# A change to a kernel

A Trainium2 kernel in Tile. Each change is traced through the code before it is run; then its result is given, and at the end why.

## The inputs

From the reference program:

~~~python
D_MODEL = 1024
BATCH = 1
SEQ = 256
DEPTH = 1
GRID_W = 64
CTX_LEN = 256
W_CONV = 1024
CONV_K = 31
W_LRU = 1024
LRU_HEADS = 8
LRU_HEAD_DIM = W_LRU // LRU_HEADS
LRU_CONV_K = 4
LRU_C = 8.0
N_GROUPS = 4
EXPERTS_PER_GROUP = 4
N_EXPERTS = N_GROUPS * EXPERTS_PER_GROUP
TOP_K_IN_GROUP = 2
D_EXPERT = 512
EPS = 1e-6
SPLITS = (W_CONV, 2 * W_CONV, 2 * W_CONV + W_LRU, 2 * W_CONV + 2 * W_LRU, 2 * W_CONV + 2 * W_LRU + D_MODEL)
REC0 = 2 * W_CONV + W_LRU
REC1 = 2 * W_CONV + 2 * W_LRU
IN_COLS = 2 * W_CONV + 2 * W_LRU + 2 * D_MODEL
kernel_name = "hybrid_conformer_rglru_hmoe_prefix_block"
~~~

The reference program's inputs, by name, type and shape:

~~~text
x: float32 [1, 256, 1024]
c: float32 [1, 1024]
ctx: float32 [1, 256, 1024]
c_ctx: float32 [1024]
w_ada: float32 [1, 1024, 6144]
b_ada: float32 [1, 6144]
g_mix: float32 [1, 1024]
w_in: float32 [1, 1024, 6144]
b_in: float32 [1, 6144]
conv_w: float32 [1, 31, 1024]
conv_b: float32 [1, 1024]
ln_g: float32 [1, 1024]
ln_b: float32 [1, 1024]
w_pa: float32 [1, 1024, 1024]
lru_conv_w: float32 [1, 4, 1024]
lru_conv_b: float32 [1, 1024]
w_r_f: float32 [1, 8, 128, 128]
b_r_f: float32 [1, 8, 128]
w_i_f: float32 [1, 8, 128, 128]
b_i_f: float32 [1, 8, 128]
lam_f: float32 [1, 1024]
w_r_b: float32 [1, 8, 128, 128]
b_r_b: float32 [1, 8, 128]
w_i_b: float32 [1, 8, 128, 128]
b_i_b: float32 [1, 8, 128]
lam_b: float32 [1, 1024]
w_pb: float32 [1, 1024, 1024]
w_o: float32 [1, 1024, 1024]
g_ffn: float32 [1, 1024]
w_grp: float32 [1, 1024, 4]
b_grp: float32 [1, 4]
w_er: float32 [1, 1024, 16]
b_er: float32 [1, 16]
w_gate: float32 [1, 16, 1024, 512]
w_up: float32 [1, 16, 1024, 512]
w_down: float32 [1, 16, 512, 1024]
g_final: float32 [1024]
~~~

## The kernel

This version passes the check below. Parts that the changes do not touch are left out, as marked.

~~~python
from contextlib import ExitStack
import concourse.bass as bass
import concourse.tile as tile
from concourse import mybir
from concourse._compat import with_exitstack
F32 = mybir.dt.float32
F32R = mybir.dt.float32r
BF = mybir.dt.bfloat16
I32 = mybir.dt.int32
AF = mybir.ActivationFunctionType
ALU = mybir.AluOpType
AX = mybir.AxisListType
PSUM = bass.MemoryType.PSUM
D = 1024
N = 256
NEXP = 16
FE = 512
EPS = 1e-6
XR0 = 3072
CAP = 64
STATIC = (8, 9, 10, 11)
NB = 15
NT = 7
NR = 4
NE = 8
L1, L2, L3, L4 = 5, 1, 3, 1
RANKS = (2, 4, 0, 8, 6)
LN2 = 0.6931471805599453
LN2_HI = 355.0 / 512.0
@with_exitstack
def hybrid_block(ctx: ExitStack, tc: tile.TileContext, a, out):
    nc = tc.nc
    V, S, P, T = nc.vector, nc.scalar, nc.gpsimd, nc.tensor
    dma, dma2, dma3 = nc.sync.dma_start, nc.scalar.dma_start, nc.gpsimd.dma_start
    in_order = [True]
    def io(ins):
        if in_order[0]:
            tc.keep_in_program_order(ins)
        return ins
    def pool(stack, name, side="left", **kw):
        return stack.enter_context(tc.tile_pool(name=name, bufs=1, side=side, **kw))
    cp = pool(ctx, "const")
    bp = pool(ctx, "big")
    wp = pool(ctx, "weights")
    front = ctx.enter_context(ExitStack())
    fp = pool(front, "front")
    ps = ctx.enter_context(tc.tile_pool(name="ps", bufs=1, space=PSUM))
    def big(shape, dt, name):
        return bp.tile(list(shape), dt, name=name, tag="b8", bufs=NB)
    def tmp(shape, dt=F32, name="t2"):
        return cp.tile(list(shape), dt, name=name, tag="t2", bufs=NT)
    def bank(tag, bufs, shape=(128, 512), dt=F32):
        return ps.tile(list(shape), dt, name=tag, tag=tag, bufs=bufs)
    def accum(i):
        return bank(("acca", "accb")[i % 2], 2)
    def misc(shape=(128, 512), dt=F32):
        return bank("misc", 2, shape, dt)
    def side_bank(shape=(128, 512)):
        return bank("side", 2, shape)
    def raw_tile(shape):
        return wp.tile(list(shape), F32, name="raw", tag="raw", bufs=NR)
    def bcast_rows(ap, n):
        return bass.AP(tensor=ap.tensor, offset=ap.offset, ap=[[0, 128], [1, n]])
    def after(ins, event):
        tc.add_manual_dep(ins.ins, event.ins.name,
                          mybir.DependencyInfo(mybir.DependencyClass.NoSync, mybir.DependencyReason.DATA),
                          reason="prefetch order")
    cc = cp.tile([128, 8, 2], F32, name="cc")
    io(dma(cc[:, :, 0], a["c"][0].rearrange("(p k) -> p k", k=8)))
    io(dma2(cc[:, :, 1], a["c_ctx"].rearrange("(p k) -> p k", k=8)))
    xt = big([128, 2, D], F32, "xt")
    xv = a["x"][0].rearrange("(b p) d -> p b d", p=128)
    io(dma(xt, xv))
    wada = a["w_ada"][0].rearrange("(p k) c -> p k c", k=8)
    jp = tmp([128, 128], I32, name="jp")
    io(P.iota(jp, pattern=[[1, 128]], base=0, channel_multiplier=-1))
    slots0 = cp.tile([128, 129], F32, name="slots0")
    io(P.iota(slots0, pattern=[[1, 129]], base=0, channel_multiplier=0,
           allow_small_or_imprecise_dtypes=True))
    slots = slots0[:, 1:129]
    ident = cp.tile([128, 128], F32, name="ident")
    io(V.tensor_scalar(ident, jp, 0.0, None, op0=ALU.is_equal))
    utri = cp.tile([128, 128], BF, name="utri")
    io(V.tensor_scalar(utri, jp, 0.0, None, op0=ALU.is_gt))
    onesb = cp.tile([128, 128], BF, name="onesb")
    io(V.memset(onesb, 1.0))
    tri4 = cp.tile([128, 4, 4], F32, name="tri4")
    io(V.tensor_tensor(tri4, slots0[:, 0:4, None].to_broadcast([128, 4, 4]),
                       slots0[:, None, 0:4].to_broadcast([128, 4, 4]), op=ALU.is_gt))
    inv = fp.tile([128, 128], F32, name="inv")
    io(V.memset(inv, 1.0 / D))
    bsel = fp.tile([44, 12], F32R, name="bsel")
    io(V.tensor_scalar(bsel, jp[0:44, 0:12], 0.0, None, op0=ALU.is_equal))
    io(V.tensor_scalar(bsel[32:44, :], jp[32:44, 32:44], 0.0, None, op0=ALU.is_equal))
    rsel = fp.tile([128, 4], F32, name="rsel")
    idh = ident.rearrange("p (h i r) -> p h i r", h=2, i=2)
    io(V.tensor_tensor(rsel.rearrange("p (i r) -> p i r", i=2), idh[:, 0, :, 0:2], idh[:, 1, :, 0:2], op=ALU.add))
    bhl = fp.tile([44, 512], F32R, name="bhl")
    io(V.tensor_scalar(bhl, slots0[0:44, 0:1].to_broadcast([44, 512]), 0.0, None, op0=ALU.mult))
    th = cp.tile([128, 8, 2], F32, name="th")
    io(S.activation(th, cc, AF.Tanh, scale=0.5))
    sc = fp.tile([128, 8, 32], F32, name="sc")
    io(V.memset(sc, 0.0))
    io(V.scalar_tensor_tensor(th, th, 1.0, cc, op0=ALU.add, op1=ALU.mult))
    io(V.tensor_scalar(sc[:, :, 0:2], th, 0.5, None, op0=ALU.mult))
    bada = a["b_ada"][0].rearrange("(g j c) -> g j c", j=4, c=512)
    adas = tc.dram_tile([2, 4, 512], F32, name="adas")
    def ada_group(g):
        arow = tmp([128, 512], name="arow")
        brow = tmp([128, 512], name="brow")
        for j in range(4):
            dma(brow[32 * j:32 * j + 1, :], bada[g, j:j + 1])
        pm = misc()
        for k in range(8):
            w = raw_tile([128, 2048])
            dma(w, wada[:, k, 2048 * g:2048 * g + 2048])
            for j in range(4):
                T.matmul(pm[32 * j:32 * j + 1, :], sc[:, k, 0:1], w[:, 512 * j:512 * j + 512],
                         start=(k == 0), stop=(k == 7))
            yield
        for j in range(4):
            o = arow[32 * j:32 * j + 1, :]
            V.tensor_tensor(o, pm[32 * j:32 * j + 1, :], brow[32 * j:32 * j + 1, :], op=ALU.add)
            dma(adas[g - 1, j:j + 1], o)
    side_work = []
    def step():
        while side_work:
            try:
                return next(side_work[0])
            except StopIteration:
                side_work.pop(0)
# ... lines 132 to 134 left out
    rows = big([128, 2, D], F32, "rows")
    VI, NV, small_loads = {}, 0, []
    brows = tmp([12, 512], name="brows")
    rows3 = rows[0:3, 1]
# ... lines 139 to 141 left out
    for name, ap in (("conv_w", a["conv_w"][0]), ("conv_b", a["conv_b"]), ("ln_g", a["ln_g"]),
# ... lines 143 to 148 left out
                     ("bib", a["b_i_b"].rearrange("l h d -> l (h d)"))):
        n = ap.shape[0]
        VI[name] = NV
        small_loads.append((rows[NV:NV + n, 0], ap))
        NV += n
    def some_small(n):
        for dst, src in small_loads[:n]:
            io(dma(dst, src))
        del small_loads[:n]
    def wload(src):
        raw = raw_tile((128, 4, 512))
        io(dma(raw, src))
        return raw
    for s4 in range(4):
        for i in range(2):
            wsc[s4, i] = big([128, 8, 256], F32, "wsc")
            io(dma(wsc[s4, i], wada[:, :, 1024 * i + 256 * s4:1024 * i + 256 * s4 + 256]))
            some_small(2)
        if s4 % 2:
# ... lines 168 to 170 left out
    def wload(src):
        raw = raw_tile((128, 4, 512))
        io(dma(raw, src))
        return raw
    MAGIC = 0x5F3759DF
    def rsqrt(m, shape, alloc, e=V):
        y = alloc(shape, "rsy")
        t = alloc(shape, "rst")
        h = alloc(shape, "rsh")
        io(e.tensor_scalar(y.bitcast(I32), m.bitcast(I32), 1, None, op0=ALU.logical_shift_right))
        io(e.tensor_scalar(y.bitcast(I32), y.bitcast(I32), -1, MAGIC, op0=ALU.mult, op1=ALU.add))
        io(e.tensor_scalar(h, m, -0.5, None, op0=ALU.mult))
        for _ in range(3):
            io(e.tensor_tensor(t, y, y, op=ALU.mult))
            io(e.tensor_tensor(t, t, h, op=ALU.mult))
            io(e.scalar_tensor_tensor(y, t, 1.5, y, op0=ALU.add, op1=ALU.mult))
        return y
    def row_rstd(ssq, name):
        m = cp.tile([128, 2], F32, name=name)
        io(V.tensor_scalar(m, ssq, EPS, None, op0=ALU.add))
        return rsqrt(m, [128, 2], lambda s, n: cp.tile(s, F32, name=name + n))
    xnT = [big([128, 4, 512], F32, f"xnT{i}") for i in range(2)]
    def norm_scaled(si, src):
        xn = big([128, 2, D], F32, "xn")
        ssq = cp.tile([128, 2], F32, name=f"ssq{si}")
        for b in range(2):
            io(S.activation(xn[:, b], src[:, b], AF.Square, scale=1.0 / 32.0, accum_out=ssq[:, b:b + 1]))
        rs = row_rstd(ssq, f"rm{si}")
        for b in range(2):
            io(S.activation(xn[:, b], src[:, b], AF.Copy, scale=rs[:, b:b + 1]))
        return xn
    def norm_turned(si, xn):
        for b in range(2):
            for h in range(2):
                pt = misc((128, 4, 128))
                for q in range(4):
                    t = 4 * h + q
                    io(T.transpose(pt[:, q, :], xn[:, b, 128 * t:128 * t + 128], ident))
                c0 = 256 * si + 128 * b
                io(V.tensor_copy(xnT[h][:, :, c0:c0 + 128], pt))
    xn_x = norm_scaled(1, xt)
    hxh, hxl = [], []
    for i in range(2):
        hxh.append(big([128, 4, 512], F32R, f"hxh{i}"))
        hxl.append(big([128, 4, 512], F32R, f"hxl{i}"))
    v3 = cp.tile([128, 8, 3], F32, name="v3")
    mod = cp.tile([128, 2, 2, 8], F32, name="mod")
    gsc = cp.tile([128, 2, 8], F32, name="gsc")
    def modulate(rr, c0, ts):
        hxs = {}
        for t in ts:
            hxs[t] = tmp([128, 256], name="hxt")
            io(V.tensor_scalar(hxs[t], xnT[t // 4][:, t % 4, c0:c0 + 256], gsc[:, rr, t:t + 1], mod[:, 0, rr, t:t + 1],
                               op0=ALU.mult, op1=ALU.add))
            io(S.activation(hxh[t // 4][:, t % 4, c0:c0 + 256], hxs[t], AF.Copy))
        for t in ts:
            hi, lo = (x[t // 4][:, t % 4, c0:c0 + 256] for x in (hxh, hxl))
            io((V if rr == 0 else P).tensor_tensor(lo, hxs[t], hi.bitcast(F32), op=ALU.subtract))
    def modulation_sums(s4):
        pm = misc((128, 256))
        for k in range(8):
            for i in range(2):
                r = 64 * (k % 2) + 32 * i
                io(T.matmul(pm[r:r + 32, :], sc[:, k], wsc[s4, i][:, k], start=(k < 2), stop=(k > 5)))
        return pm
    def modulation(s4, pm):
# ... lines 237 to 240 left out
        for q in range(2):
            io(T.matmul(pa[:, q].rearrange("p i r -> p (i r)"), arow[:, 128 * q:128 * q + 128], rsel,
                        start=True, stop=True))
        io(V.tensor_tensor(mod[:, :, :, ts], pa.rearrange("p q i r -> p i r q"),
                        v3[:, ts, 1:3].rearrange("p q i -> p i q")[:, :, None].to_broadcast([128, 2, 2, 2]), op=ALU.add))
        io(V.scalar_tensor_tensor(gsc[:, :, ts], mod[:, 1, :, ts], 1.0,
                               v3[:, None, ts, 0].to_broadcast([128, 2, 2]), op0=ALU.add, op1=ALU.mult))
        modulate(0, 256, (2 * s4, 2 * s4 + 1))
    lo_share = [2]
    def wsplit(raw):
        hi = wp.tile([128, 4, 512], F32R, name="wh", tag="wh", bufs=2)
        lo = wp.tile([128, 4, 512], F32R, name="wl", tag="wl", bufs=2)
        for ks in (slice(0, 2), slice(2, 4)):
            io(S.activation(hi[:, ks], raw[:, ks], AF.Copy))
        n = lo_share[0]
        for e, ks in ((V, slice(0, n)), (P, slice(n, 2)), (P, slice(max(n, 2), 4))):
            if ks.stop > ks.start:
                io(e.tensor_tensor(lo[:, ks], raw[:, ks], hi[:, ks].bitcast(F32), op=ALU.subtract))
        return hi, lo
    def mms(ops, start, stop, w=1):
        first, final = {}, {}
        n = [(i, pr) for i in range(len(ops)) for pr in ((0, 0), (0, 1) if w == 0 else (1, 0))] + \
            [(i, (1, 0) if w == 0 else (0, 1)) for i in range(len(ops))]
        for j, (i, pr) in enumerate(n):
            first.setdefault(id(ops[i][0]), j)
            final[id(ops[i][0])] = j
        for j, (i, pr) in enumerate(n):
            o, l, r = ops[i]
            ins = io(T.matmul(o, l[pr[0]], r[pr[1]], start=start and first[id(o)] == j,
                              stop=stop and final[id(o)] == j))
        return ins
    last = [None]
    def add_bias(o, i):
        io(T.matmul(o, bsel[:, i:i + 1].to_broadcast([44, 128]), bhl, start=True, stop=False))
    def project(act, w, c0, bias=None, split=False, between=None):
        wv = w.rearrange("(k p) c -> p k c", p=128)
        o = [accum(0), accum(1)]
        if bias is not None:
            for b in range(2):
                add_bias(o[b], bias)
        def part(h):
            return wsplit(wload(wv[:, 4 * h:4 * h + 4, c0:c0 + 512]))
        parts = [part(0), part(1)] if between else None
        for h in range(2):
            wh, wl = parts[h] if parts else part(h)
            for bs in ((0,), (1,)) if split and h else ((0, 1),):
                last[0] = mms([(o[b], [x(4 * h + k, b) for x in act], (wh[:, k], wl[:, k]))
                               for k in range(4) for b in bs], start=(h == 0 and bias is None), stop=(h == 1))
# ... lines 289 to 293 left out
    def cm(t):
        return lambda kk, b: t[:, kk, 128 * b:128 * b + 128]
    def to_cm(src):
        pt = misc((128, 4, 128))
        for q in range(4):
            T.transpose(pt[:, q, :], src[:, 128 * q:128 * q + 128], ident)
        return pt
    zpad = []
    def glu_gate(ov, ou):
        ts = []
        for b in range(2):
            ts.append(tmp([128, 512]))
            io(S.activation(ts[b], ov[b], AF.Tanh, scale=0.5))
            io(V.scalar_tensor_tensor(ts[b], ts[b], 1.0, ou[b], op0=ALU.add, op1=ALU.mult))
        return ts
    def glu(h, ts):
        z = big([128, 4, 4, 94], F32, f"zpad{h}")
        P.memset(z[:, :, :, 0:15], 0.0)
        P.memset(z[:, :, :, 79:94], 0.0)
        for b in range(2):
            S.activation(z[:, :, 2 * b:2 * b + 2, 15:79],
                         to_cm(ts[b]).rearrange("p q (r w) -> p q r w", r=2), AF.Copy, scale=0.5)
        zpad.append(z)
        for q in range(4):
            t = 4 * h + q
            S.activation(yc[:, t].rearrange("p (r w) -> p r w", r=4), z[:, q, :, 0:64], AF.Identity,
                         scale=vec("conv_w", t, 0), bias=vec("conv_b", t))
    def glu_products(c0, h, w):
        mms([(og[c0][b], [x(4 * h + k, b) for x in hx], (w[0][:, k], w[1][:, k]))
             for k in range(4) for b in range(2)], start=False, stop=(h == 1))
    pms = modulation_sums(0)
    pv = side_bank((128, 8, 3))
    for t in range(8):
        io(T.transpose(pv[:, t], rows3[:, 128 * t:128 * t + 128], ident[0:3, 0:3]))
    io(V.tensor_copy(v3, pv))
    io(V.tensor_copy(bhl[0:12, :], brows))
    io(V.tensor_tensor(bhl[32:44, :], brows, bhl[0:12, :].bitcast(F32), op=ALU.subtract))
    norm_turned(1, xn_x)
    og = {c0: [accum(0), accum(1)] for c0 in (1024, 0)}
    for c0 in (1024, 0):
        for b in range(2):
# ... lines 335 to 349 left out
    ct = big([128, 2, D], F32, "ct")
    dma(ct, a["ctx"][0].rearrange("(b p) d -> p b d", p=128))
    cn = norm_scaled(0, ct)
    gs = glu_gate(og[1024], og[0])
    def context_rows():
        norm_turned(0, cn)
        for t in range(0, 8, 2):
            modulate(1, 0, (t, t + 1))
    oy0 = project(hx, win, 2048, 4, between=context_rows)
    in_order[0] = False
    lo_share[0] = 1
    pv = side_bank((128, 8, 64))
    for t in range(8):
        T.transpose(pv[:, t, 0:NV], rows[0:NV, 0, 128 * t:128 * t + 128], ident[0:NV, 0:NV])
    vt = cp.tile([128, 8, NV], F32, name="vt")
    S.activation(vt, pv[:, :, 0:NV], AF.Copy)
    def vec(name, t, off=0):
        i = VI[name] + off
        return vt[:, t, i:i + 1]
    yc = big([128, 8, 256], F32, "yc")
    glu(0, gs)
    def c16(name):
        return cp.tile([128, 8, 2], F32, name=name)
    lam = vt[:, :, VI["lam_f"]:VI["lam_f"] + 2]
    mx, ab, ee, ng, gt, sx, n8, p4 = (c16(n) for n in ("mx", "ab", "ee", "ng", "gt", "sx", "n8", "p4"))
    zz, z2, pol = ng, gt, sx
    V.tensor_scalar(mx, lam, -1.0, 0.0, op0=ALU.mult, op1=ALU.max)
    V.scalar_tensor_tensor(ab, mx, 2.0, lam, op0=ALU.mult, op1=ALU.add)
    V.tensor_scalar(ab, ab, 87.0, None, op0=ALU.min)
    V.memset(sx, 1.0)
    V.memset(ng, 0.0)
    for j in range(6, -1, -1):
        st_ = float(2 ** j)
        V.tensor_scalar(gt, ab, st_ * LN2_HI, None, op0=ALU.is_ge)
        V.scalar_tensor_tensor(ab, gt, -st_ * LN2_HI, ab, op0=ALU.mult, op1=ALU.add)
        V.scalar_tensor_tensor(ng, gt, st_, ng, op0=ALU.mult, op1=ALU.add)
        V.tensor_scalar(gt, gt, 2.0 ** -st_ - 1.0, 1.0, op0=ALU.mult, op1=ALU.add)
        V.tensor_tensor(sx, sx, gt, op=ALU.mult)
# ... lines 388 to 390 left out
        V.tensor_tensor(ee, ee, ab, op=ALU.mult)
        V.tensor_scalar(ee, ee, -1.0 / j, 1.0, op0=ALU.mult, op1=ALU.add)
    V.tensor_tensor(ee, ee, sx, op=ALU.mult)
    V.tensor_scalar(zz, ee, 2.0, None, op0=ALU.add)
    V.reciprocal(zz, zz)
    V.tensor_tensor(zz, zz, ee, op=ALU.mult)
    V.tensor_tensor(z2, zz, zz, op=ALU.mult)
    V.tensor_scalar(pol, z2, 1.0 / 17.0, 1.0 / 15.0, op0=ALU.mult, op1=ALU.add)
    for cf in (13, 11, 9, 7, 5, 3, 1):
        V.tensor_tensor(pol, pol, z2, op=ALU.mult)
        V.tensor_scalar(pol, pol, 1.0 / cf, None, op0=ALU.add)
    V.tensor_tensor(pol, pol, zz, op=ALU.mult)
    V.scalar_tensor_tensor(pol, pol, 2.0, mx, op0=ALU.mult, op1=ALU.add)
    V.tensor_scalar(n8, pol, -8.0, None, op0=ALU.mult)
    V.tensor_scalar(p4, pol, 4.0, None, op0=ALU.mult)
    lnh = c16("lnh")
    V.tensor_scalar(lnh, vt[:, :, VI["ln_g"]:VI["ln_g"] + 2], 0.5, None, op0=ALU.mult)
    wex = (a["w_gate"][0], a["w_up"][0], a["w_down"][0])
    PAT = "b" * (L1 + L2 + L3) + "r" * NR + "hlhl" + "b" * L4
    groups = [("s", 0, 2), ("s", 2, 2)] + [("d", r, 4 if r == 8 else 2) for r in RANKS]
    chunks = []
    for g, (_, _, ne) in enumerate(groups):
        for key, kk in ((0, 8), (1, 8), (2, 4)):
            for h in range(2):
                for i in range(ne):
                    chunks.append((g, key, i, h, kk))
    wt = {}
    nxt = [0, 0]
    eps = []
    def chunk_tile(m):
        nxt[1] += 1
        kind = PAT[(nxt[1] - 1) % len(PAT)]
        if kind == "b":
            return big([128, m, 2048 // m], F32, "ew")
        tag, bufs = {"r": ("raw", NR), "h": ("wh", 2), "l": ("wl", 2)}[kind]
        return wp.tile([128, m, 2048 // m], F32, name="ew", tag=tag, bufs=bufs)
    def load_chunk(p, key, i, h, kk, idx=None):
        m = kk // 2
        t = wt[p, key, i, h] = chunk_tile(m)
        if idx is None:
            src = wex[key][STATIC[groups[p][1] + i]].rearrange("(p k) c -> p k c", k=kk)
            return dma(t, src[:, m * h:m * h + m, :])
        return P.indirect_dma_start(out=t.rearrange("p k c -> p (k c)"), out_offset=None,
                                    in_=wex[key].rearrange("e (r k) c -> (e r) (k c)", k=m),
                                    in_offset=bass.IndirectOffsetOnAxis(ap=idx[:, i, h:h + 1], axis=0))
    def next_items():
        pd = eps[0].tile([128, 2, 2], F32, name="pd", tag="pd", bufs=2)
        wd = eps[0].tile([128, 2, 2], F32, name="wd", tag="wd", bufs=2)
        idx = eps[0].tile([128, 2, 2], I32, name="idx", tag="idx", bufs=2)
        for i in range(2):
            m = eps[0].tile([128, 1], F32, name="im", tag="im", bufs=2)
            sel = eps[0].tile([128, 16], F32, name="isel", tag="isel", bufs=2)
            q = eps[0].tile([128, 2, 16], F32, name="iq", tag="iq", bufs=2)
# ... lines 444 to 447 left out
            V.tensor_scalar(sel, iota16, m, None, op0=ALU.is_equal)
            sb = sel[:, None].to_broadcast([128, 2, 16])
            for src, dst in ((posl, pd), (w16, wd)):
                V.tensor_tensor(q, src, sb, op=ALU.mult)
# ... lines 452 to 457 left out
    def load(n, event=None):
        for c in chunks[nxt[0]:nxt[0] + n]:
            kind, r, ne = groups[c[0]]
            ins = load_chunk(*c, idx=None if kind == "s" else idxd[:, r:r + ne])
            if event is not None:
                after(ins, event)
            nxt[0] += 1
    wr = cp.tile([128, 8, 20], F32, name="wr")
    br20 = cp.tile([128, 20], F32, name="br20")
    for t, ap in ((wr[:, :, 0:4], a["w_grp"][0].rearrange("(k p) c -> p k c", p=128)),
                  (wr[:, :, 4:20], a["w_er"][0].rearrange("(k p) c -> p k c", p=128)),
                  (br20[:, 0:4], bcast_rows(a["b_grp"][0], 4)), (br20[:, 4:20], bcast_rows(a["b_er"][0], 16))):
        after(dma3(t, ap), last[0])
    yl = big([128, 8, 256], F32, "yl")
# ... lines 472 to 535 left out
    def gelu_branch(h, oy=None):
        oy = oy or project(hx, win, 2560, 5)
        for b in range(2):
            q2 = tmp([128, 512])
            S.activation(q2, oy[b], AF.Square)
            P.tensor_scalar(q2, q2, 0.044715, 1.0, op0=ALU.mult, op1=ALU.add)
            V.tensor_tensor(q2, q2, oy[b], op=ALU.mult)
            S.activation(q2, q2, AF.Tanh, scale=0.7978845608028654)
            V.scalar_tensor_tensor(q2, q2, 1.0, oy[b], op0=ALU.add, op1=ALU.mult)
            S.activation(gT[:, 4 * h:4 * h + 4, 128 * b:128 * b + 128], to_cm(q2), AF.Copy, scale=0.5)
    tg = {}
    def gate_branch(i, h):
        if i not in tg:
            tg[i] = big([128, 2, D], F32, f"tga{i}")
        og = project(hx, win, 4096 + 1024 * i + 512 * h, 8 + 2 * i + h)
        for b in range(2):
            S.activation(tg[i][:, b, 512 * h:512 * h + 512], og[b], AF.Tanh, scale=0.5)
# ... lines 553 to 572 left out
    ev_hx = last[0]
    load(L1, ev_hx)
    for t in range(8):
        yo = yc[:, t].rearrange("p (r w) -> p r w", r=4)
# ... lines 577 to 587 left out
        T.matmul(pvr, inv, q2, start=(t == 0), stop=(t == 7))
    lm = tmp([128, 256], name="lm")
    V.tensor_scalar(lm, pvr, EPS, None, op0=ALU.add)
# ... lines 591 to 593 left out
    for t in range(8):
        V.tensor_tensor(yc[:, t], yc[:, t], ly, op=ALU.mult)
        w2 = tmp([128, 256])
        S.activation(w2, yc[:, t], AF.Identity, scale=lnh[:, t, 0:1], bias=lnh[:, t, 1:2])
        t2 = tmp([128, 256])
        S.activation(t2, w2, AF.Tanh)
        V.scalar_tensor_tensor(t2, t2, 1.0, w2, op0=ALU.add, op1=ALU.mult)
        S.activation(ah[:, t], t2, AF.Copy)
        P.tensor_tensor(al[:, t], t2, ah[:, t].bitcast(F32), op=ALU.subtract)
    lo_share[0] = 2
    mg = big([128, 2, D], F32, "mg")
    for h in range(2):
        hs = slice(512 * h, 512 * h + 512)
        ob = project((cm(mh), cm(ml)), a["w_pb"][0], 512 * h)
        for b in range(2):
            V.scalar_tensor_tensor(mg[:, b, hs], tg[1][:, b, hs], 1.0, ob[b], op0=ALU.add, op1=ALU.mult)
    ev_pb = last[0]
    load(L2, ev_pb)
    gh = big([128, 8, 256], F32R, "gh")
    gl = big([128, 8, 256], F32R, "gl")
    for h in range(2):
        hs = slice(512 * h, 512 * h + 512)
        oa = project((cm(ah), cm(al)), a["w_pa"][0], 512 * h)
        for b in range(2):
            t2 = tmp([128, 512])
            V.scalar_tensor_tensor(t2, tg[0][:, b, hs], 1.0, oa[b], op0=ALU.add, op1=ALU.mult)
            V.tensor_tensor(mg[:, b, hs], mg[:, b, hs], t2, op=ALU.add)
            t3 = tmp([128, 4, 128])
            S.activation(t3, to_cm(mg[:, b, hs]), AF.Copy, scale=0.5)
            sl = (slice(None), slice(4 * h, 4 * h + 4), slice(128 * b, 128 * b + 128))
            S.activation(gh[sl], t3, AF.Copy)
            V.tensor_tensor(gl[sl], t3, gh[sl].bitcast(F32), op=ALU.subtract)
    ev_pa = last[0]
    load(L3, ev_pa)
    adv = adas.rearrange("g j c -> (g j c)")
    rw1 = big([128, 2, D], F32, "rw1")
    rw2 = big([128, 2, D], F32, "rw2")
    gt1, gff, sc2, gs = rw1[:, 0], rw1[:, 1], rw2[:, 0], rw2[:, 1]
    for t, ap in ((gt1, adv[0:1024]), (gff, a["g_ffn"][0]), (sc2, adv[2048:3072])):
        after(dma(t, bcast_rows(ap, D)), ev_pb)
    sh8 = cp.tile([128, 8], F32, name="sh8")
    after(dma(sh8, adv[1024:2048].rearrange("(p k) -> p k", k=8)), ev_pb)
    V.scalar_tensor_tensor(sc2, sc2, 1.0, gff, op0=ALU.add, op1=ALU.mult)
    V.tensor_tensor(gs, gt1, sc2, op=ALU.mult)
    shk = tmp([8, 128], name="shk")
    after(dma(shk, adv[1024:2048].rearrange("(k p) -> k p", p=128)), ev_pb)
    psh = side_bank((128, 8))
    T.transpose(psh, shk, ident[0:8, 0:8])
    shT = cp.tile([128, 8], F32, name="shT")
    V.tensor_copy(shT, psh)
    psr = side_bank((128, 20))
    for k in range(8):
        T.matmul(psr, shT[:, k:k + 1].to_broadcast([128, 128]), wr[:, k], start=(k == 0), stop=(k == 7))
    V.tensor_tensor(br20, br20, psr, op=ALU.add)
    ssq2 = cp.tile([128, 2, 2], F32, name="ssq2")
    xs = big([128, 2, D], F32, "xs")
    for b in range(2):
        P.tensor_tensor(xs[:, b], xt[:, b], sc2, op=ALU.mult)
    xsh = big([128, 2, 8, 128], F32R, "xsh")
    xsl = big([128, 2, 8, 128], F32R, "xsl")
    lg20 = cp.tile([128, 2, 20], F32, name="lg20")
    plg = [None, None]
    for h in range(2):
        hs = slice(512 * h, 512 * h + 512)
        oo = project((cm(gh), cm(gl)), a["w_o"][0], 512 * h, split=True)
        for b in range(2):
            t3 = tmp([128, 512])
            V.tensor_tensor(t3, oo[b], gs[:, hs], op=ALU.mult)
            x_ins = V.tensor_tensor(xs[:, b, hs], xs[:, b, hs], t3, op=ALU.add)
            t2 = tmp([128, 512])
            after(V.tensor_tensor(t2, oo[b], gt1[:, hs], op=ALU.mult), x_ins)
            V.tensor_tensor(xt[:, b, hs], xt[:, b, hs], t2, op=ALU.add)
            xsT = tmp([128, 4, 128], name="xsT")
            S.activation(xsT, to_cm(xs[:, b, hs]), AF.Copy)
            S.activation(t2, xt[:, b, hs], AF.Square, scale=1.0 / 32.0, accum_out=ssq2[:, b, h:h + 1])
            if h == 0:
                plg[b] = side_bank((128, 20))
            for k in range(4 * h, 4 * h + 4):
                T.matmul(plg[b], xsT[:, k % 4], wr[:, k], start=(k == 0), stop=(k == 7))
            xk = xs[:, b, hs].rearrange("t (p k) -> t k p", k=8)
            ps_ = slice(64 * h, 64 * h + 64)
            S.activation(xsh[:, b, :, ps_], xk, AF.Copy)
# ... lines 676 to 678 left out
    eps.append(ep)
    load(NR + 4)
    rp = pool(front, "route", side="right")
    C2 = 2 * CAP
    r2s = []
    for b in range(2):
        ms = cp.tile([128, 1], F32, name=f"ms{b}")
        V.scalar_tensor_tensor(ms, ssq2[:, b, 0:1], EPS, ssq2[:, b, 1:2], op0=ALU.add, op1=ALU.add)
        r2s.append(rsqrt(ms, [128, 1], lambda s, n: cp.tile(s, F32, name=f"r2{b}" + n)))
        V.scalar_tensor_tensor(lg20[:, b], plg[b], r2s[b], br20, op0=ALU.mult, op1=ALU.add)
    def small(shape, name, dt=F32):
        return rp.tile([128] + shape, dt, name=name)
    def onehot(dst, at, n):
        m = at.shape[2]
        for b in range(2):
            V.tensor_tensor(dst[:, b].rearrange("t (e s) -> t e s", s=n),
                            slots[:, None, 0:n].to_broadcast([128, m, n]),
                            at[:, b, :, None].to_broadcast([128, m, n]), op=ALU.is_equal)
    def gather(dst, sg, ns, kb):
        pr = side_bank((128, ns))
        for b in range(2):
            T.matmul(pr, r2s[b].to_broadcast([128, 128]), sg[:, b].bitcast(F32), start=(b == 0), stop=(b == 1))
        rb = tmp([128, ns], name="rb")
        V.tensor_copy(rb, pr)
        for k0 in range(0, 8, kb):
            pt = misc((128, kb, ns))
            for k in range(k0, k0 + kb):
                i = 0
                for b in range(2):
                    for src in (xsh, xsl):
                        T.matmul(pt[:, k - k0], src[:, b, k, :], sg[:, b], start=(i == 0), stop=(i == 3))
                        i += 1
            V.tensor_tensor(dst[:, k0:k0 + kb], pt, rb[:, None].to_broadcast([128, kb, ns]), op=ALU.mult)
            for k in range(k0, k0 + kb):
                S.activation(dst[:, k], dst[:, k], AF.Identity, bias=sh8[:, k:k + 1])
    def gathered(*parts):
        sg = tmp([128, 2, 256], F32R, name="sg")
        c = 0
        for at, n in parts:
            onehot(sg[:, :, c:c + n * at.shape[2]], at, n)
            c += n * at.shape[2]
        hg = big([128, 8, 256], F32, "hg")
        gather(hg, sg, 256, 2)
        return sg, hg
# ... lines 723 to 725 left out
    eq = tmp(s4, name="eq")
    V.tensor_tensor(rk, lv[:, :, None].to_broadcast(s4), lv[:, :, :, None].to_broadcast(s4), op=ALU.is_gt)
    V.tensor_tensor(eq, lv[:, :, None].to_broadcast(s4), lv[:, :, :, None].to_broadcast(s4), op=ALU.is_equal)
    V.tensor_tensor(eq, eq, tri4[:, None].to_broadcast(s4), op=ALU.mult)
    V.tensor_tensor(rk, rk, eq, op=ALU.add)
    place = small([10, 4], "place")
    V.tensor_reduce(place, rk, op=ALU.add, axis=AX.X)
# ... lines 733 to 738 left out
    mskb = small([2, 4, 4], "mskb", BF)
    V.tensor_tensor(mskb, goh[:, :, :, None].to_broadcast(e44), two[:, :, 1:5], op=ALU.mult)
    mk16 = mskb.rearrange("t b g e -> t b (g e)")
    pc = side_bank((128, 3, 16))
    T.matmul(pc[:, 0], utri, mk16[:, 0], start=True, stop=True)
    T.matmul(pc[:, 1], onesb, mk16[:, 0], start=True, stop=False)
    T.matmul(pc[:, 1], utri, mk16[:, 1], start=False, stop=True)
    T.matmul(pc[:, 2], onesb, mk16[:, 0], start=True, stop=False)
    T.matmul(pc[:, 2], onesb, mk16[:, 1], start=False, stop=True)
    pos = ep.tile([128, 2, 16], F32, name="pos")
    V.scalar_tensor_tensor(pos, pc[:, 0:2], 1.0, mk16, op0=ALU.add, op1=ALU.mult)
# ... lines 750 to 752 left out
    V.tensor_reduce(gmx, gl4, op=ALU.max, axis=AX.X)
    gd = small([2, 4], "gd")
    V.tensor_tensor(gd, gl4, gmx[:, :, None].to_broadcast([128, 2, 4]), op=ALU.subtract)
    S.activation(gd, gd, AF.Tanh, scale=-0.5)
    V.tensor_scalar(gd, gd, 1.0, None, op0=ALU.add)
    V.reciprocal(gd, gd)
    pg = small([2], "pg")
    V.tensor_reduce(pg, gd, op=ALU.add, axis=AX.X)
    V.tensor_scalar(pg, pg, 2.0, -4.0, op0=ALU.mult, op1=ALU.add)
    V.reciprocal(pg, pg)
    V.tensor_scalar(pg, pg, 0.25, None, op0=ALU.mult)
# ... lines 764 to 768 left out
    V.tensor_reduce(dd, es, op=ALU.add, axis=AX.X)
    S.activation(dd, dd, AF.Tanh, scale=-0.5)
    V.tensor_tensor(sgn, sgn, dd[:, :, :, None].to_broadcast(e44), op=ALU.mult)
    V.tensor_tensor(sgn, two[:, :, 1:5], sgn, op=ALU.subtract)
    gp = small([2, 4], "gp")
    V.tensor_tensor(gp, goh, pg[:, :, None].to_broadcast([128, 2, 4]), op=ALU.mult)
    w16 = ep.tile([128, 2, 16], F32, name="w16")
    V.tensor_tensor(w16.rearrange("t b (g e) -> t b g e", g=4), sgn, gp[:, :, :, None].to_broadcast(e44), op=ALU.mult)
    iota16 = ep.tile([128, 16], F32, name="iota16")
    P.iota(iota16, pattern=[[1, 16]], base=-16, channel_multiplier=0, allow_small_or_imprecise_dtypes=True)
    row0 = ep.tile([128, 2], F32, name="row0")
    P.iota(row0, pattern=[[1, 2]], base=4096, channel_multiplier=2, allow_small_or_imprecise_dtypes=True)
    def rows12(m):
        return m[:, None].to_broadcast([128, 12, 16])
    nd = small([16], "nd")
    V.scalar_tensor_tensor(nd, iota16, -1.0 / 16, pc[:, 2], op0=ALU.mult, op1=ALU.add)
    V.tensor_scalar(nd[:, STATIC[0]:STATIC[0] + 4], iota16[:, STATIC[0]:STATIC[0] + 4], 1.0 / 16, -1.0,
                    op0=ALU.mult, op1=ALU.add)
    gr = tmp([128, 16, 16], name="gr")
    V.tensor_tensor(gr, nd[:, None].to_broadcast([128, 16, 16]), nd[:, :, None].to_broadcast([128, 16, 16]),
                    op=ALU.is_gt)
    rank = small([16], "rank")
    V.tensor_reduce(rank, gr, op=ALU.add, axis=AX.X)
    sel = tmp([128, 12, 16], name="sel")
    V.tensor_tensor(sel, rows12(rank), slots0[:, 0:12, None].to_broadcast([128, 12, 16]), op=ALU.is_equal)
    sq = tmp([128, 2, 12, 16], name="sq")
    V.tensor_tensor(sq[:, 0], sel, rows12(iota16), op=ALU.mult)
    ids = small([12], "ids")
    V.tensor_reduce(ids, sq[:, 0], op=ALU.add, axis=AX.X)
    idxd = ep.tile([128, 12, 2], I32, name="idxd")
    V.scalar_tensor_tensor(idxd, ids[:, :, None].to_broadcast([128, 12, 2]), 256.0,
                           row0[:, None].to_broadcast([128, 12, 2]), op0=ALU.mult, op1=ALU.add)
    posd = ep.tile([128, 2, 14], F32, name="posd")
    wd12 = ep.tile([128, 2, 12], F32, name="wd12")
    selb = sel[:, None].to_broadcast([128, 2, 12, 16])
    for src, dsts in ((pos, ((posd[:, :, 0:2], 0), (posd[:, :, 4:14], 2))), (w16, ((wd12, 0),))):
        V.tensor_tensor(sq, selb, src[:, :, None].to_broadcast([128, 2, 12, 16]), op=ALU.mult)
        for dst, r in dsts:
            V.tensor_reduce(dst, sq[:, :, r:r + dst.shape[2]], op=ALU.add, axis=AX.X)
    V.tensor_scalar(posd[:, :, 2:4], posd[:, :, 0:2], -float(CAP), None, op0=ALU.add)
    done = small([16], "done")
    V.tensor_scalar(done, rank, 2.0, float(CAP), op0=ALU.is_lt, op1=ALU.mult)
    V.tensor_scalar(done, done, float(CAP), None, op0=ALU.add)
    few = small([16], "few")
    for r, d in ((8.0, -float(CAP // 2)), (12.0, float(CAP // 2))):
        V.tensor_scalar(few, rank, r, d, op0=ALU.is_ge, op1=ALU.mult)
        V.tensor_tensor(done, done, few, op=ALU.add)
    rem = ep.tile([128, 16], F32, name="rem")
    V.tensor_tensor(rem, pc[:, 2], done, op=ALU.subtract)
    posl = ep.tile([128, 2, 16], F32, name="posl")
    V.tensor_tensor(posl, pos, done[:, None].to_broadcast([128, 2, 16]), op=ALU.subtract)
    more = small([3, 16], "more")
    for j in range(3):
        V.tensor_scalar(more[:, j], rem, float(CAP * j), None, op0=ALU.is_gt)
    cf = small([1], "cf")
    V.tensor_reduce(cf, more.rearrange("t j e -> t (j e)"), op=ALU.add, axis=AX.X)
    cint = ep.tile([128, 1], I32, name="cint")
    V.tensor_copy(cint, cf)
    front.close()
    gg = big([128, 2, D], F32, "gg")
    dma3(gg[:, 0], bcast_rows(adv[3072:4096], D))
    dma3(gg[:, 1], bcast_rows(a["g_final"], D))
    load(L4)
    def count(i):
        return nc.values_load(cint[0:1, i:i + 1], min_val=0, max_val=N)
    def to_slots(st, sg):
        pst = misc((128, 2, 128))
        for b in range(2):
            T.transpose(pst[:, b, :], sg[:, b].bitcast(F32), ident)
        V.tensor_copy(st, pst)
    def swiglu(t1, ac, g, u, n):
        S.activation(t1[:n], g, AF.Tanh, scale=0.5)
        V.scalar_tensor_tensor(t1[:n], t1[:n], 1.0, g, op0=ALU.add, op1=ALU.mult)
        V.tensor_tensor(ac[:n].rearrange("s k p -> s p k"), t1[:n].rearrange("s (p k) -> s p k", k=4),
                        u.rearrange("s (p k) -> s p k", k=4), op=ALU.mult)
    def scatter(od, st, ws):
        for c in range(2):
            cs = slice(512 * c, 512 * c + 512)
            yv = tmp([128, 512], name="yv")
            yh, yl = (tmp([128, 512], F32R, name=n) for n in ("yh", "yl"))
            V.scalar_tensor_tensor(yv, od[c], ws, gg[:, 0, cs], op0=ALU.mult, op1=ALU.mult)
            S.activation(yh, yv, AF.Copy)
            V.tensor_tensor(yl, yv, yh.bitcast(F32), op=ALU.subtract)
            for b in range(2):
                po = side_bank()
                T.matmul(po, st[:, b, :], yh, start=True, stop=False)
                T.matmul(po, st[:, b, :], yl, start=False, stop=True)
                V.tensor_tensor(xt[:, b, cs], xt[:, b, cs], po, op=ALU.add)
    def up(p, ne, key, sls):
        o = [accum(j) for j in range(len(sls))]
        n = 128 // ne
        for k in range(8):
            for j, sl in enumerate(sls):
                for i in range(ne):
                    T.matmul(o[j][n * i:n * i + n, :], sl(i, k), wt[p, key, i, k // 4][:, k % 4, :],
                             start=(k == 0), stop=(k == 7))
            if k % 4 == 3 and p < 8:
                load(ne)
        return o
    def down(p, ne, at, final=True):
        od = [accum(1), accum(1)]
        n = 128 // ne
        for k in range(4):
            for c in range(2):
                for i in range(ne):
                    T.matmul(od[c][n * i:n * i + n, :], at[:, k, n * i:n * i + n],
                             wt[p, 2, i, k // 2][:, k % 2, 512 * c:512 * c + 512], start=(k == 0), stop=(k == 3))
            if k % 2 and final and p < 8:
                load(ne)
        return od
    def turned(ac, n):
        pt = misc((128, 4, 128))
        for q in range(4):
            T.transpose(pt[:, q, :n], ac[:n, q, :], ident[:n, :n])
        return pt[:, :, :n]
    def slot_weights(sg, w):
        ne = w.shape[2]
        n = 128 // ne
        ws = eps[0].tile([128, 1], F32, name="ws", tag="ws", bufs=3)
        pw = side_bank((128, ne))
        for b in range(2):
            T.matmul(pw, sg[:, b].bitcast(F32), w[:, b], start=(b == 0), stop=(b == 1))
        for i in range(ne):
            V.tensor_copy(ws[n * i:n * i + n], pw[n * i:n * i + n, i:i + 1])
        return ws
    def run(p, ne, sls):
        acs = []
        for og, ou in zip(up(p, ne, 0, sls), up(p, ne, 1, sls)):
            t1, ac = tmp([128, 512], name="t1"), tmp([128, 4, 128], name="ac")
            swiglu(t1, ac, og, ou, 128)
            acs.append(ac)
        return acs
    def finish(p, ne, ac, sg, ws, final=True):
        at = tmp([128, 4, 128], name="at")
        S.activation(at, turned(ac, 128), AF.Copy)
        st = tmp([128, 2, 128], F32R, name="st")
        to_slots(st, sg)
        scatter(down(p, ne, at, final), st, ws)
    def columns(hg, e0, step, n):
        return lambda i, k: hg[:, k, e0 + step * i:e0 + step * i + n]
    def extra_pair():
        pd, wd, idx = next_items()
        sg, hg = gathered((pd, C2))
        s2 = tmp([128, 2, 2, CAP], F32R, name="s2")
        V.tensor_copy(s2, sg.rearrange("t b (i s) -> t b i s", i=2)[:, :, :, 0:CAP].bitcast(F32))
        s2 = s2.rearrange("t b i s -> t b (i s)")
        ws = slot_weights(s2, wd)
        for c in chunks[:12]:
            load_chunk(8, *c[1:], idx=idx)
        finish(8, 2, run(8, 2, [columns(hg, 0, C2, CAP)])[0], s2, ws)
    def group(p, parts):
        kind, r, ne = groups[p]
        w = (wst if kind == "s" else wd12)[:, :, r:r + ne]
        acs = run(p, ne, [columns(hg, c, 128 // ne, 128 // ne) for _, hg, c in parts])
        def rest():
            for j, (sg, _, c) in enumerate(parts):
                sl = sg[:, :, c:c + 128]
                finish(p, ne, acs[j], sl, slot_weights(sl, w), j == len(parts) - 1)
        return rest
    wst = w16[:, :, STATIC[0]:STATIC[0] + 4]
# ... lines 929 to 931 left out
    slot_of = {("s", 0): ("s", 0), ("s", 2): ("s", C2), ("d", 0): (0, 0), ("d", 2): (2, 0), ("d", 4): (2, C2),
               ("d", 6): (6, 0), ("d", 8): (6, C2)}
    made = {"s": qs}
    def parts_of(p):
        kind, r, _ = groups[p]
        key, c = slot_of[kind, r]
        if key not in made:
            made[key] = gathered(*places[key])
        return [(*made[key], x) for x in ((0, C2) if (kind, r) == ("d", 0) else (c,))]
    parts = parts_of(0)
    for p in range(len(groups)):
        then = group(p, parts)
        if p + 1 < len(groups):
            parts = parts_of(p + 1)
        then()
    with tc.If(count(0) > 0):
        extra_pair()
        with tc.If(count(0) > 2):
            extra_pair()
            with tc.If(count(0) > 4):
                extra_pair()
                with tc.If(count(0) > 6):
                    extra_pair()
    ssq3 = cp.tile([128, 2, 2], F32, name="ssq3")
    for b in range(2):
        for h in range(2):
            t2 = tmp([128, 512])
            S.activation(t2, xt[:, b, 512 * h:512 * h + 512], AF.Square, scale=1.0 / 32.0,
                         accum_out=ssq3[:, b, h:h + 1])
    ms3 = cp.tile([128, 2], F32, name="ms3")
    V.tensor_tensor(ms3, ssq3[:, :, 0], ssq3[:, :, 1], op=ALU.add)
    r3 = row_rstd(ms3, "r3")
    ov_ = out[0].rearrange("(b p) d -> p b d", p=128)
    for b in range(2):
        for h in range(2):
            hs = slice(512 * h, 512 * h + 512)
            t2 = tmp([128, 512])
            V.scalar_tensor_tensor(t2, xt[:, b, hs], r3[:, b:b + 1], gg[:, 1, hs], op0=ALU.mult, op1=ALU.mult)
            (dma if h else dma2)(ov_[:, b, hs], t2)
_INS = ["x", "c", "ctx", "c_ctx", "w_ada", "b_ada", "g_mix", "w_in", "b_in", "conv_w", "conv_b", "ln_g", "ln_b",
        "w_pa", "lru_conv_w", "lru_conv_b", "w_r_f", "b_r_f", "w_i_f", "b_i_f", "lam_f", "w_r_b", "b_r_b",
        "w_i_b", "b_i_b", "lam_b", "w_pb", "w_o", "g_ffn", "w_grp", "b_grp", "w_er", "b_er", "w_gate", "w_up",
        "w_down", "g_final"]
def kernel(**inputs):
    import numpy as _np
    import concourse.bacc as _bacc
    from concourse.bass_utils import run_bass_kernel_spmd as _run
    nc = _bacc.Bacc("TRN2", target_bir_lowering=False, num_devices=1)
    arrays, aps = {}, {}
    for name in _INS:
        v = _np.ascontiguousarray(inputs[name])
        arrays[f"in_{name}_dram"] = v
        aps[name] = nc.dram_tensor(f"in_{name}_dram", v.shape, mybir.dt.from_np(v.dtype), kind="ExternalInput").ap()
    out = nc.dram_tensor("out_0_dram", (1, N, D), F32, kind="ExternalOutput").ap()
    with tile.TileContext(nc, schedule_with_timeline_sim=True) as tc:
        hybrid_block(tc, aps, out)
    r = _run(nc, [arrays], core_ids=[0])
    return r.results[0]["out_0_dram"]
~~~

## The check

Each version is built for the chip and then run in the instruction-level simulator with its race detector on. The run must end, and the outputs must be finite and agree with the reference within bounds. A version can fail by a data race, a semaphore race, a deadlock, NaN or inf, wrong values, a read of memory that it has not written, or a refusal by the build. The simulator fills memory that was never written with NaN and refuses most reads of bytes that still belong to an earlier tile. Tile gives a tile its slot at its first write; tiles of one tag take their slots in the order in which the code first writes them, while other ready work may be reordered; a deadlock over slots is found when the kernel is built. The race detector takes semaphore waits and drains, with what follows from them, as order. Queue order serves between TensorE's matmuls and transposes, except in the row-tile case below; on another engine it does not order a compute instruction's write after an earlier compute instruction's read, whatever the distance. It also counts as data races, when nothing orders them, two engines on one PSUM bank and 32-partition quadrant, reads included; two matmuls from different row tiles of one tiling mode into one bank and quadrant; and two Pool instructions in which different Q7 cores both read or both write the same 16 partitions, the cores being counted from each operand's start partition. A wait on an engine's compute instruction covers its earlier compute instructions. Most reads of SBUF or PSUM bytes last written under another tensor's name are refused, padding included.

## Change 1, to the kernel above

~~~diff
--- before.py
+++ after.py
@@ -20,10 +20,11 @@
 CAP = 64
 STATIC = (8, 9, 10, 11)
 NB = 15
-NT = 7
-NR = 4
+NT = 8
+NS = 3
+NR = 3
 NE = 8
-L1, L2, L3, L4 = 5, 1, 3, 1
+L1, L2, L3, L4 = 5, 1, 3, 2
 RANKS = (2, 4, 0, 8, 6)
 LN2 = 0.6931471805599453
 LN2_HI = 355.0 / 512.0
@@ -47,6 +48,8 @@
     ps = ctx.enter_context(tc.tile_pool(name="ps", bufs=1, space=PSUM))
     def big(shape, dt, name):
         return bp.tile(list(shape), dt, name=name, tag="b8", bufs=NB)
+    def half(shape, dt=F32, name="t1"):
+        return cp.tile(list(shape), dt, name=name, tag="t1", bufs=NS)
     def tmp(shape, dt=F32, name="t2"):
         return cp.tile(list(shape), dt, name=name, tag="t2", bufs=NT)
     def bank(tag, bufs, shape=(128, 512), dt=F32):
@@ -65,7 +68,7 @@
         tc.add_manual_dep(ins.ins, event.ins.name,
                           mybir.DependencyInfo(mybir.DependencyClass.NoSync, mybir.DependencyReason.DATA),
                           reason="prefetch order")
-    cc = cp.tile([128, 8, 2], F32, name="cc")
+    cc = fp.tile([128, 8, 2], F32, name="cc")
     io(dma(cc[:, :, 0], a["c"][0].rearrange("(p k) -> p k", k=8)))
     io(dma2(cc[:, :, 1], a["c_ctx"].rearrange("(p k) -> p k", k=8)))
     xt = big([128, 2, D], F32, "xt")
@@ -95,9 +98,9 @@
     rsel = fp.tile([128, 4], F32, name="rsel")
     idh = ident.rearrange("p (h i r) -> p h i r", h=2, i=2)
     io(V.tensor_tensor(rsel.rearrange("p (i r) -> p i r", i=2), idh[:, 0, :, 0:2], idh[:, 1, :, 0:2], op=ALU.add))
-    bhl = fp.tile([44, 512], F32R, name="bhl")
+    bhl = tmp([44, 512], F32R, name="bhl")
     io(V.tensor_scalar(bhl, slots0[0:44, 0:1].to_broadcast([44, 512]), 0.0, None, op0=ALU.mult))
-    th = cp.tile([128, 8, 2], F32, name="th")
+    th = fp.tile([128, 8, 2], F32, name="th")
     io(S.activation(th, cc, AF.Tanh, scale=0.5))
     sc = fp.tile([128, 8, 32], F32, name="sc")
     io(V.memset(sc, 0.0))
@@ -213,9 +216,9 @@
     for i in range(2):
         hxh.append(big([128, 4, 512], F32R, f"hxh{i}"))
         hxl.append(big([128, 4, 512], F32R, f"hxl{i}"))
-    v3 = cp.tile([128, 8, 3], F32, name="v3")
-    mod = cp.tile([128, 2, 2, 8], F32, name="mod")
-    gsc = cp.tile([128, 2, 8], F32, name="gsc")
+    v3 = fp.tile([128, 8, 3], F32, name="v3")
+    mod = fp.tile([128, 2, 2, 8], F32, name="mod")
+    gsc = fp.tile([128, 2, 8], F32, name="gsc")
     def modulate(rr, c0, ts):
         hxs = {}
         for t in ts:
@@ -361,7 +364,7 @@
     pv = side_bank((128, 8, 64))
     for t in range(8):
         T.transpose(pv[:, t, 0:NV], rows[0:NV, 0, 128 * t:128 * t + 128], ident[0:NV, 0:NV])
-    vt = cp.tile([128, 8, NV], F32, name="vt")
+    vt = fp.tile([128, 8, NV], F32, name="vt")
     S.activation(vt, pv[:, :, 0:NV], AF.Copy)
     def vec(name, t, off=0):
         i = VI[name] + off
@@ -369,7 +372,7 @@
     yc = big([128, 8, 256], F32, "yc")
     glu(0, gs)
     def c16(name):
-        return cp.tile([128, 8, 2], F32, name=name)
+        return fp.tile([128, 8, 2], F32, name=name)
     lam = vt[:, :, VI["lam_f"]:VI["lam_f"] + 2]
     mx, ab, ee, ng, gt, sx, n8, p4 = (c16(n) for n in ("mx", "ab", "ee", "ng", "gt", "sx", "n8", "p4"))
     zz, z2, pol = ng, gt, sx
@@ -631,6 +634,10 @@
     gt1, gff, sc2, gs = rw1[:, 0], rw1[:, 1], rw2[:, 0], rw2[:, 1]
     for t, ap in ((gt1, adv[0:1024]), (gff, a["g_ffn"][0]), (sc2, adv[2048:3072])):
         after(dma(t, bcast_rows(ap, D)), ev_pb)
+    gf8 = cp.tile([8, 128], F32, name="gf8")
+    after(dma(gf8, a["g_final"].rearrange("(k c) -> k c", c=128)), ev_pb)
+    gt2 = cp.tile([128, D], F32, name="gt2")
+    after(dma(gt2, bcast_rows(adv[3072:4096], D)), ev_pb)
     sh8 = cp.tile([128, 8], F32, name="sh8")
     after(dma(sh8, adv[1024:2048].rearrange("(p k) -> p k", k=8)), ev_pb)
     V.scalar_tensor_tensor(sc2, sc2, 1.0, gff, op0=ALU.add, op1=ALU.mult)
@@ -698,7 +705,7 @@
         pr = side_bank((128, ns))
         for b in range(2):
             T.matmul(pr, r2s[b].to_broadcast([128, 128]), sg[:, b].bitcast(F32), start=(b == 0), stop=(b == 1))
-        rb = tmp([128, ns], name="rb")
+        rb = half([128, ns], name="rb")
         V.tensor_copy(rb, pr)
         for k0 in range(0, 8, kb):
             pt = misc((128, kb, ns))
@@ -825,9 +832,6 @@
     cint = ep.tile([128, 1], I32, name="cint")
     V.tensor_copy(cint, cf)
     front.close()
-    gg = big([128, 2, D], F32, "gg")
-    dma3(gg[:, 0], bcast_rows(adv[3072:4096], D))
-    dma3(gg[:, 1], bcast_rows(a["g_final"], D))
     load(L4)
     def count(i):
         return nc.values_load(cint[0:1, i:i + 1], min_val=0, max_val=N)
@@ -846,7 +850,7 @@
             cs = slice(512 * c, 512 * c + 512)
             yv = tmp([128, 512], name="yv")
             yh, yl = (tmp([128, 512], F32R, name=n) for n in ("yh", "yl"))
-            V.scalar_tensor_tensor(yv, od[c], ws, gg[:, 0, cs], op0=ALU.mult, op1=ALU.mult)
+            V.scalar_tensor_tensor(yv, od[c], ws, gt2[:, cs], op0=ALU.mult, op1=ALU.mult)
             S.activation(yh, yv, AF.Copy)
             V.tensor_tensor(yl, yv, yh.bitcast(F32), op=ALU.subtract)
             for b in range(2):
@@ -901,7 +905,7 @@
     def finish(p, ne, ac, sg, ws, final=True):
         at = tmp([128, 4, 128], name="at")
         S.activation(at, turned(ac, 128), AF.Copy)
-        st = tmp([128, 2, 128], F32R, name="st")
+        st = half([128, 2, 128], F32R, name="st")
         to_slots(st, sg)
         scatter(down(p, ne, at, final), st, ws)
     def columns(hg, e0, step, n):
@@ -913,6 +917,7 @@
         V.tensor_copy(s2, sg.rearrange("t b (i s) -> t b i s", i=2)[:, :, :, 0:CAP].bitcast(F32))
         s2 = s2.rearrange("t b i s -> t b (i s)")
         ws = slot_weights(s2, wd)
+        nxt[1] = L1 + L2 + L3
         for c in chunks[:12]:
             load_chunk(8, *c[1:], idx=idx)
         finish(8, 2, run(8, 2, [columns(hg, 0, C2, CAP)])[0], s2, ws)
@@ -941,9 +946,14 @@
     parts = parts_of(0)
     for p in range(len(groups)):
         then = group(p, parts)
-        if p + 1 < len(groups):
+        if p + 1 == len(groups):
+            then()
+        elif len(parts) == 1:
             parts = parts_of(p + 1)
-        then()
+            then()
+        else:
+            then()
+            parts = parts_of(p + 1)
     with tc.If(count(0) > 0):
         extra_pair()
         with tc.If(count(0) > 2):
@@ -952,6 +962,10 @@
                 extra_pair()
                 with tc.If(count(0) > 6):
                     extra_pair()
+    gfin = [accum(1) for _ in range(2)]
+    for k in range(8):
+        T.matmul(gfin[k // 4][:, 128 * (k % 4):128 * (k % 4) + 128], ident[0:8, k:k + 1].to_broadcast([8, 128]), gf8,
+                 start=True, stop=True)
     ssq3 = cp.tile([128, 2, 2], F32, name="ssq3")
     for b in range(2):
         for h in range(2):
@@ -966,7 +980,7 @@
         for h in range(2):
             hs = slice(512 * h, 512 * h + 512)
             t2 = tmp([128, 512])
-            V.scalar_tensor_tensor(t2, xt[:, b, hs], r3[:, b:b + 1], gg[:, 1, hs], op0=ALU.mult, op1=ALU.mult)
+            V.scalar_tensor_tensor(t2, xt[:, b, hs], r3[:, b:b + 1], gfin[h], op0=ALU.mult, op1=ALU.mult)
             (dma if h else dma2)(ov_[:, b, hs], t2)
 _INS = ["x", "c", "ctx", "c_ctx", "w_ada", "b_ada", "g_mix", "w_in", "b_in", "conv_w", "conv_b", "ln_g", "ln_b",
         "w_pa", "lru_conv_w", "lru_conv_b", "w_r_f", "b_r_f", "w_i_f", "b_i_f", "lam_f", "w_r_b", "b_r_b",
~~~

### Trace

1. Hunks, in order.
- Constants: tag "t2" 7→8 slots; new tag "t1" with 3; tag "raw" 4→3; `L4` 1→2. `PAT` changes with `NR` and `L4`.
- `half`: tag "t1" in `cp`.
- `cc`, `th`, `v3`, `mod`, `gsc`, `vt`, `c16` tiles: `cp`→`fp`.
- `bhl`: `fp`→tag "t2", long-lived.
- New `gf8` [8,128] and `gt2` [128,1024] in `cp`, loaded by `dma` after `ev_pb`.
- `rb`, `st`: "t2"→"t1".
- `gg` (tag "b8") and its two `dma3` loads removed; `scatter` reads `gt2`.
- `extra_pair` resets `nxt[1]` to 9.
- Group loop: with two parts, `then()` precedes `parts_of(p + 1)`.
- `gfin`: two "accb" banks, eight matmuls, read in the last multiply.

2. SBUF total per partition. Before: b8 15×8 KiB = 120, raw 4×8 = 32, wh and wl 2×8 each = 32, t2 7×2 = 14; 198 KiB. After: 120 + 24 + 32 + t2 16 + t1 3×1 (`rb` 256×4 B, `st` 2×128×4 B) + `gt2` 4 + `gf8` 0.5 = 199.5 KiB. In bytes: −8192 +2048 +3072 +4096 +512 = +1536; `bhl` leaving `fp` gives −2048, so the front phase nets −512. After `front.close()` the growth is +1536 less the small tiles moved to `fp`, while `fp` is gone. The size of `rp` is left out in part, so the full total cannot be formed. The front peak shrinks, so no refusal follows from the printed lines.

3. Are the tiles moved to `fp` read after `front.close()`? `cc`, `th` feed `sc`; `v3`, `mod`, `gsc` feed `modulate`; `vt`, `n8`, `p4`, `lnh` serve the conv, recurrent and layer-norm parts. The printed lines after the close read `sh8`, `r2s`, `ident`, `slots`, which stay in `cp`, plus `ep` tiles. Closed.

4. `bhl` in "t2". It is first written before the other "t2" tiles except `jp`, and is held until the last `add_bias`, before `ev_hx`. 8 − 1 = 7 slots remain for the rest during that time, as before. `V.tensor_scalar(bhl, ...)` writes all 44 partitions × 512 under its own name before `add_bias` reads them.

5. `gt2`, `gf8`. `adv[3072:4096]` is `adas[1, 2:4]`, written by `ada_group(2)`. The manual edge makes the load follow `ev_pb`. The passing `sc2` load reads `adv[2048:3072]` = `adas[1, 0:2]` from the same generator's final loop under the same edge; all four stores are traced in one resumption, so rows 2, 3 are traced before the new read. The drain of `side_work` is left out. Both loads are f32 to f32, legal on the SP queue.

6. `gfin`. Matmul k computes out[m, n] = Σ_p ident[p, k]·gf8[p, n] = g_final[128k + n]; K = 8, M = 128, N = 128. k = 0 fills gfin[0][:, 0:128], k = 5 gfin[1][:, 128:256], k = 7 gfin[1][:, 384:512]. Does `start=True` on k = 1 spoil k = 0? The Trainium skill, PSUM — Partial Sum Buffer, states that it clears the written bits and not the data; nothing accumulates. All eight use row tile 0. The final `scalar_tensor_tensor` has one PSUM input, and `gfin[h]` matches columns `hs`. Only VectorE reads it. The "accb" slots were released by `od` readers in `scatter`.

7. `PAT` length. Before: 9 + 4 + 4 + 1 = 18. After: 9 b, 3 r, hlhl, 2 b = 18. Chunks: five groups of ne = 2 besides one more static (six × 12 = 72) plus 24 for rank 8; 96. Order: s0, s2, d2, d4, d0, d8, d6 at chunks 0, 12, 24, 36, 48, 60, 84.

8. Prefetch depth. Before: 5+1+3 + `load(NR + 4)` = 8 + L4 = 1 → 18. After: 9 + 7 + 2 = 18. One full period is held: 11 b, 3 raw (of 3), 2 wh, 2 wl. Chunk n+18 has the kind of chunk n, and is loaded after consumption: `up` loads ne at k = 3 and 7, `down` at k = 1 and 3. For p = 0: chunks 0,1 read at k 0–3, then 18,19 loaded. For rank 8: 60–63 read, then 78–81. For its slot each load waits on earlier-traced matmuls. The dynamic chunks start at 24, loaded inside p = 0, after `idxd` is written.

9. Does "b8" suffice? 15 slots: `xt`, `xsh`, `xsl`, 11 chunks = 14, leaving one for `hg`. Before: `xt`, `xsh`, `xsl`, `gg`, 10 chunks = 14, also one. `xs`, `rw1`, `rw2`, `gh`, `gl` end before the expert phase. A new `hg` in `parts_of(p + 1)` waits on the old `hg`, whose readers are the `up` matmuls of group p, already traced. p = 1→2: `qs` hg last read in `run(1)`; new key 2. p = 2→3: key 2 reused. p = 3→4: key 0. p = 4→5: key 6. p = 5→6: reused. Closed. The static gather `qs` is left out.

10. The d0 group with two parts. `up` takes acca and accb; both `up` calls are evaluated first: acca 2, accb 2, within bufs 2. `down(final=False)` for part 0 loads nothing, part 1 loads; the load count per group stays 12. With the new order, `finish` runs twice, then `gathered` for key 6; its `hg` slot was freed by `run(4)`.

11. "t1" with 3 slots. placeholder At most two overlap.

12. "t2" in the expert phase. Single part: sg(old), ac, sg(new), at, yv, yh, yl = 7 of 8. Two parts: sg, two ac, at, yv, yh, yl = 7 (`t1` ended). `extra_pair`: s2, ac, at, yv, yh, yl. No cycle.

13. `extra_pair` reset. By then all 96 chunks are consumed. With `nxt[1] = 9`, chunks use `PAT[9..17]` = r r r h l h l b b, then `PAT[0..2]` = b b b: 3 raw of 3, wh 2, wl 2, 5 b. All twelve are held at once with `hg`: xt, xsh, xsl, hg, 5 = 9 of 15. `load(ne)` is off since p = 8. Keys `wt[8, key, i, h]` are all 12 filled.

14. "raw" with 3 slots in the front. `project` with `between` loads two parts; each raw is freed by `wsplit`, two wh and wl held. `ada_group` uses a raw and its matmuls within one step. Lines 168–170, 335–349 concern early prefetch: the loop `if s4 % 2:` runs at s4 = 1, 3, its body is left out. Four raws prefetched under program order could form a cycle; the deciding lines are left out, as are `recurrent` and `recurrent_in`.

15. Removed waits. The two `dma3` loads go; `gg`'s slot wait goes with them. Neighbouring Pool work is iota and indirect DMA under Tile's dependencies.

16. Weighing. No printed line yields a fault. The residual risk is a slot deadlock from `NR = 3` in unprinted prefetch lines, then space. The riskiest new access is the `gfin` read, closed by eight `start=True, stop=True` matmuls covering all 1024 columns. The forecast is a pass.

Verdict before the run: it passes the check (chance of passing: 62 in 100).

### Result

The version passed the check.

## Why change 1 passed

A near version deadlocked:

~~~text
DeadlockException: Deadlock detected!
Tile hg_4587 (needed by I-4548, BassTileConditionalBlock from kernel.py::954) is waiting for a slot of tag 'b8' of pool 'big' (bufs=15); only 4 of that tag's slots are held (by gfin_4468, xsh_2755, xsl_2756, xt_73), but this control-flow block can't start until as many are free as its body uses.
If the tiles on a line above must be live at the same time, raise bufs= for their tag or give some of them another tag.
  line 993, in kernel: with tile.TileContext(nc, schedule_with_timeline_sim=True) as tc:
~~~

From that version to this one (the hunks that bear on the fault; 5 others are left out):

~~~diff
--- before.py
+++ after.py
@@ -913,4 +918,5 @@
         s2 = s2.rearrange("t b i s -> t b (i s)")
         ws = slot_weights(s2, wd)
+        nxt[1] = L1 + L2 + L3
         for c in chunks[:12]:
             load_chunk(8, *c[1:], idx=idx)
@@ -942,7 +948,4 @@
         then = group(p, parts)
         if p + 1 == len(groups):
-            gfin = big([128, D], F32, "gfin")
-            dma(gfin, bcast_rows(a["g_final"], D))
-        if p + 1 == len(groups):
             then()
         elif len(parts) == 1:
@@ -960,4 +963,8 @@
                 with tc.If(count(0) > 6):
                     extra_pair()
+    gfin = [accum(1) for _ in range(2)]
+    for k in range(8):
+        T.matmul(gfin[k // 4][:, 128 * (k % 4):128 * (k % 4) + 128], ident[0:8, k:k + 1].to_broadcast([8, 128]), gf8,
+                 start=True, stop=True)
     ssq3 = cp.tile([128, 2, 2], F32, name="ssq3")
     for b in range(2):
@@ -974,5 +981,5 @@
             hs = slice(512 * h, 512 * h + 512)
             t2 = tmp([128, 512])
-            V.scalar_tensor_tensor(t2, xt[:, b, hs], r3[:, b:b + 1], gfin[:, hs], op0=ALU.mult, op1=ALU.mult)
+            V.scalar_tensor_tensor(t2, xt[:, b, hs], r3[:, b:b + 1], gfin[h], op0=ALU.mult, op1=ALU.mult)
             (dma if h else dma2)(ov_[:, b, hs], t2)
 _INS = ["x", "c", "ctx", "c_ctx", "w_ada", "b_ada", "g_mix", "w_in", "b_in", "conv_w", "conv_b", "ln_g", "ln_b",
~~~

The weakest place was the slot count of tag "b8" (`NB = 15`) at the nested `tc.If` blocks. The rule comes from the message: a control-flow block cannot start until as many slots of a tag are free as its body uses, where slots already held by tiles that the body uses count too.

In the near version `gfin = big([128, D], F32, "gfin")` was loaded inside the last group, between `group(p, parts)` and `then()`, and held across the blocks. The message names four holders, `gfin_4468`, `xsh_2755`, `xsl_2756` and `xt_73`, so 11 slots were free, fewer than the block's body uses by the builder's count, and `hg_4587` waited. That version had no reset of `nxt[1]`. Its `NR` and `L4` are not printed. If they were 4 and 2, its `PAT` had 9 + 4 + 4 + 2 = 19 entries, 96 mod 19 = 1, and the first `extra_pair` took `PAT[1]` to `PAT[12]`, eight "b" chunks plus `hg`; those nine tiles alone would fit 11 free slots. The exact count the builder made over the four nested calls is not printed.

One edit keeps this version clear. `gfin = [accum(1) for _ in range(2)]` is built in PSUM after the blocks, so only `xt`, `xsh` and `xsl` are held and 12 slots are free. `nxt[1] = L1 + L2 + L3` makes each call take r r r h l h l and five "b", six "b8" tiles with `hg`.

On a chip. No chip run of this version is shown, and a pass in the simulator leaves that open.

The trace in hindsight. Step 13 came to the place: with the reset to 9, five "b" chunks plus `hg`, `xt`, `xsh`, `xsl` give 9 of 15. It counted one `extra_pair` as an ordinary ring and did not apply the block's entry rule over four nested calls. Step 16 named the `gfin` read as the riskiest access and missed that placing `gfin` outside "b8" frees a slot across the blocks. Step 7 is awkward in "five groups of ne = 2 besides one more static" but right: two static and four dynamic groups make the six, and 72 + 24 = 96 stands. Steps 2, 4, 5, 9 and 14 rested on left-out lines. The pass settles the doubts on `NR = 3` and on space for this build.

To carry over. When a change adds a long-lived tile to a tag or shifts a rotation counter such as `nxt[1]` ahead of a `tc.If` block, subtract from `bufs` the slots held at entry by tiles that the body does not use, and compare the rest with the slots of that tag that the body, nested calls included, uses. That is not the plain count of tiles it allocates: four calls of six tiles each pass here with 12 slots free.
